# A change to a kernel

A Trainium2 kernel in raw Bass. Each change is traced through the code before it is run; then its result is given, and at the end why.

## The inputs

From the reference program:

~~~python
D_MODEL = 1024
BATCH = 1
SEQ = 1024
DEPTH = 1
MIX_WIDTH = D_MODEL
C_CONV = MIX_WIDTH // 2
CONV_HEADS = 8
C_POOL = MIX_WIDTH - C_CONV
POOL_WINDOWS = (2, 4, 8, 16)
N_POOL_GROUPS = len(POOL_WINDOWS)
POOL_GROUP = C_POOL // N_POOL_GROUPS
CONV_K = 31
D_FF = ((8 * D_MODEL // 3 + 255) // 256) * 256
D_PLE = 256
EPS = 1e-6
kernel_name = "hybrid_conformer_conv_multiscale_pool_block"
_drawn_inputs = setup_inputs
def setup_inputs(seed: int = 0) -> dict:
    key = jax.random.key(seed)
    ks = jax.random.split(key, 20)
    L, D = DEPTH, D_MODEL
    n = lambda k, shape, fan: jax.random.normal(k, shape, jnp.float32) * (fan ** -0.5)
    gain = lambda k, shape: 1.0 + 0.05 * jax.random.normal(k, shape, jnp.float32)
    return {
        "x": jax.random.normal(ks[0], (BATCH, SEQ, D), jnp.float32),
        "p": jax.random.normal(ks[1], (DEPTH, BATCH, SEQ, D_PLE), jnp.float32),
        "g_mix": gain(ks[2], (L, D)),
        "w_in": n(ks[3], (L, D, 2 * C_CONV + C_POOL), D),
        "conv_w": n(ks[4], (L, CONV_K, C_CONV), CONV_K),
        "conv_b": 0.02 * jax.random.normal(ks[5], (L, C_CONV), jnp.float32),
        "ln_g": gain(ks[6], (L, C_CONV)),
        "ln_b": 0.02 * jax.random.normal(ks[7], (L, C_CONV), jnp.float32),
        "pool_w": n(ks[8], (L, N_POOL_GROUPS, POOL_GROUP, POOL_GROUP), POOL_GROUP),
        "pool_scale": gain(ks[9], (L, C_POOL)),
        "w_out": n(ks[10], (L, MIX_WIDTH, D), MIX_WIDTH),
        "g_ffn": gain(ks[11], (L, D)),
        "w_gate_up": n(ks[12], (L, D, 2 * D_FF), D),
        "w_down": n(ks[13], (L, D_FF, D), D_FF),
        "g_ple_gate": gain(ks[14], (L, D)),
        "w_ple_gate": n(ks[15], (L, D, D), D),
        "w_ple_up": n(ks[16], (L, D_PLE, D), D_PLE),
        "g_ple_post": gain(ks[17], (L, D)),
        "g_final": gain(ks[18], (D,)),
    }
def setup_inputs(seed=0):
    import zlib
    import numpy as np
    out = dict(_drawn_inputs(seed))
    spreads = {}
    factors = {'conv_b': 3.937, 'ln_b': 8.0, 'g_ple_gate': 8.0, 'g_ple_post': 3.139}
    for name, (base, spread) in spreads.items():
        noise = np.random.default_rng([zlib.crc32(name.encode()), seed]).standard_normal(out[name].shape)
        drawn = base * np.exp(spread * noise) if base else spread * noise
        out[name] = __import__('jax').numpy.asarray(drawn.astype(out[name].dtype))
    for name, factor in factors.items():
        out[name] = (out[name] * factor).astype(out[name].dtype)
    return out
~~~

## The kernel

This version passes the check below. Parts that the changes do not touch are left out, as marked.

~~~python
import math
from contextlib import ExitStack
import numpy as np
import concourse.bass as bass
from concourse import mybir
F32, F32R, BF16 = mybir.dt.float32, mybir.dt.float32r, mybir.dt.bfloat16
ALU, ACT = mybir.AluOpType, mybir.ActivationFunctionType
P = 128
# ... lines 9 to 14 stand in the diff
                 g_final, out):
    SEQ, D = x.shape[1], x.shape[2]
    C = conv_w.shape[2]
    TAPS = conv_w.shape[1]
    GROUPS = pool_w.shape[1]
# ... lines 20 to 25 stand in the diff
    HALVES = SEQ // BANK
    HT = TT // HALVES
    NCH = F // (2 * P)
    QUADS = F // P
    PAIRS = QUADS // 2
# ... lines 31 to 39 left out
    w_out_v = w_out[0].rearrange("(k p) n -> p k n", p=P)
    w_dn_v = w_down[0].rearrange("(f p) n -> p f n", p=P)
# ... lines 42 to 47 stand in the diff
        place, free_from = {}, [1152]
        assert nc.sbuf_base <= free_from[0]
# ... lines 50 to 55 left out
        def sem(name):
            return ctx.enter_context(nc.semaphore(name))
# ... lines 58 to 61 left out
        act_hi = sb("act_hi", [P, KD, SEQ], F32R)
        act_lo = sb("act_lo", [P, KD, SEQ], F32R)
# ... lines 64 to 67 left out
        raw = sb("raw", [P, 4, 1024])
        raw_b = sb("raw_b", [P, 2, 1024])
# ... lines 70 to 84 left out
        bst = sb("bst", [P, TT, 6])
        mv = sb("mv", [P, TT, 2])
        lrs = sb("lrs", [P, TT])
        ps = ctx.enter_context(nc.psum_tensor("ps", [P, 8, BANK], F32))
        u_bytes = 4 * KC * UW
        gtmp = over("gtmp", [P, 8, BANK], "resid")
        s4 = over("s4", [P, 4, BANK], "resid", u_bytes)
# ... lines 92 to 110 left out
        gcol = cvec[:, 4 * KC:4 * KC + KD]
        def s1(m):
            return (gain[:, 0:BANK] if m == 3 else scr[:, 2, 0:BANK]).rearrange("p (k s) -> p k s", k=4)
# ... lines 114 to 119 stand in the diff
            piece = w[:, 2 * (m % 2):2 * (m % 2) + 2, :].rearrange("p a (b n) -> p (a b) n", n=2 * P)
# ... lines 121 to 125 left out
        gain_in = sem("gain_in")
# ... lines 127 to 129 left out
        raw_in = [sem(f"raw_in{j}") for j in range(2)]
# ... lines 131 to 137 stand in the diff
        w0_step = sem("w0_step")
# ... lines 139 to 141 left out
        xn_ok = sem("xn_ok")
# ... lines 143 to 148 stand in the diff
        ab_ev = sem("ab_ev")
# ... lines 150 to 173 left out
        q_mm = sem("q_mm")
# ... lines 175 to 183 stand in the diff
        silu_ok = sem("silu_ok")
        mix_lo_ok = sem("mix_lo_ok")
        x1_stored = [sem(f"x1_stored{j}") for j in range(4)]
        a21_ok = sem("a21_ok")
        fa_hi = sem("fa_hi")
        fa_lo = sem("fa_lo")
        fs1_ok = sem("fs1_ok")
        fs2_ok = sem("fs2_ok")
        fs3_ok = sem("fs3_ok")
        fs4_ok = sem("fs4_ok")
        fs1_hi = sem("fs1_hi")
        fs2_hi = sem("fs2_hi")
        fs34_hi = sem("fs34_hi")
        fs1_lo = sem("fs1_lo")
# ... lines 198 to 218 left out
        gs1_ok = sem("gs1_ok")
# ... lines 220 to 226 stand in the diff
        e_lo = sem("e_lo")
# ... lines 228 to 246 left out
        N_IN, N_PLE, N_WO = 12, KP, KD
        ROWS = 97
        N_TABLES = 3 + sum(2 << g for g in range(GROUPS))
        GU0 = N_IN + N_PLE + N_WO
# ... lines 251 to 254 left out
        LN_BANK = ((6, 7, 6, 7), (4, 5, 0, 1))
# ... lines 256 to 298 left out
        E_SUM = ((0, 0), (1, 1), (0, 1), (0, 1), (1, 1), (0, 0), (1, 0))
        E_FORM = {1: 0, 2: 1, 4: 2, 5: 3, 6: 4, 7: 5, 3: 6}
# ... lines 301 to 325 left out
        PG_LOAD = {24: 0, 25: 1, 27: 2, 37: 3, 41: 4, 45: 5, 48: 6, 58: 7}
# ... lines 327 to 337 left out
        def xn_place(n):
            return scr[:, n % 2, :]
        def xg_place(t):
            first = 1 + 4 * (t % 2)
# ... lines 342 to 348 left out
        FA, FS = 3 * HT, HT
# ... lines 350 to 396 left out
        def _(sp):
# ... lines 398 to 403 left out
            def load_stripe(j, half, signal):
                first = j * C + half * P
# ... lines 406 to 429 left out
            sp.wait_ge(w_lo, S_B)
            load_cols(w_in_v, 256, C + 256)
            sp.dma_start(raw_b[:, :, :].rearrange("p a (t d) -> p (a t) d", d=DP), p_v).then_inc(rawb_in, DMA)
            sp.dma_start(pw_raw[:, :].rearrange("p (g d) -> p g d", g=GROUPS),
                         pool_w[0].rearrange("g c d -> c g d")).then_inc(rawb_in, DMA)
            sp.wait_ge(w_lo, S_PLE)
            load_cols(w_in_v, 2 * C + 256, 2 * C)
            sp.wait_ge(p_turned, KP)
            sp.dma_start(raw_b[:, :, :], w_pu_v).then_inc(rawb_in, DMA)
            sp.wait_ge(w_lo, S_WOQ)
            load_rows(0, w_out_v[:, 4:6, :])
            load_rows(1, w_out_v[:, 6:8, :])
            for t in range(TT):
                if t == TT - 2:
                    sp.wait_ge(w_lo, S_WOQ + 2)
                    load_rows(1, w_out_v[:, 2:4, :])
                sp.wait_ge(e_ok, t + 1)
                sp.dma_start(e_dram[t], raw_b[:, t % 2, :]).then_inc(e_stored[t % 2], DMA)
            sp.wait_ge(w_lo, S_WOQ + 4)
            load_rows(0, w_out_v[:, 0:2, :])
            for t in range(2):
                sp.wait_ge(e_stored[t], DMA * (TT // 2))
                load_x(t, raw_b[:, t, :])
            sp.wait_ge(taps_done, ops_before(2 * KC - 1) + 2)
            load_gain(g_ffn[0])
            def load_quad(q):
                for col in range(2):
                    sp.dma_start(raw[:, 2 * (q % 2) + col, :].rearrange("p (k n) -> p k n", n=P),
# ... lines 458 to 471 stand in the diff
                for n, form in enumerate((3, 5, 4, 6)):
                    sp.wait_ge(in_s_ok, 4 * j + n + 1)
                    store_in(form, j, in_s[:, form - 3, :])
            def load_step(n):
                pi, i, j = e_step(n)
                if n >= 6:
                    sp.wait_ge(e_lo, 2 * (n - 6) + 2)
# ... lines 479 to 485 stand in the diff
                if i in E_B2:
                    f, d = E_B2[i]
                    if i == 7 or j >= 3:
                        sp.wait_ge(et_ok, t_count(n) - 2 if j >= 3 else PAIRS - 2 + j)
# ... lines 490 to 509 left out
            store_pair(PAIRS - 1)
            for n in range(6, STEPS):
                load_step(n)
# ... lines 513 to 520 stand in the diff
                    if PG_LOAD[n] >= 3:
                        low, diff = pg_rows_read(*divmod(PG_LOAD[n] - 3, 2))
                        sp.wait_ge(pg_lo, low)
# ... lines 524 to 530 left out
            def next_e(t):
                sp.wait_ge(ge_ok, t - 2)
# ... lines 533 to 541 stand in the diff
            store_out(0)
# ... lines 543 to 552 left out
            sp.dma_start(out_v[EVEN_ODD[t - 1]][:, C0], raw[:, 2, C1]).then_inc(out_stored[0], DMA)
# ... lines 554 to 560 left out
        def _(pool):
# ... lines 562 to 568 left out
            def lo(dst, src, hi, done):
                pool.tensor_tensor(dst, src, hi.bitcast(F32), ALU.subtract).then_inc(done, 1)
# ... lines 571 to 578 left out
            pool.memset(raw_b[0:ROWS, 1, 0:P], 1.0).then_inc(ident_ok, 1)
# ... lines 580 to 589 left out
            for half in range(2):
                part = slice(4 * half, 4 * half + 4)
# ... lines 592 to 649 left out
            def window(s):
                g = V_GROUP[s]
                src = wide[:, 3 * (s % 2), :]
                pool.wait_ge(v_ev, s + 1)
                for j in range(g + 1):
# ... lines 655 to 658 left out
                    pool.tensor_tensor(dst[:, HEADPAD:], src[:, HEADPAD:],
                                       src[:, HEADPAD - sh:HEADPAD + SEQ - sh], ALU.add).then_inc(win_step, 1)
                    src = dst
# ... lines 662 to 664 left out
                first = src[:, HEADPAD:HEADPAD + (2 << g)]
                pool.tensor_tensor(first, first, head[:, g, 0:2 << g], ALU.mult).then_inc(head_ok, 1)
# ... lines 667 to 670 left out
                pool.tensor_tensor(scr[:, s % 2, :], src[:, HEADPAD:], scr[:, s % 2, :], ALU.subtract)\
                    .then_inc(pooled_ok, 1)
                pool.wait_ge(pooled_ok, s + 1)
            def pooled_low(s):
# ... lines 675 to 681 stand in the diff
                split_row(raw, 3 - j, ws_hi[:, j, :], ws_lo[:, j, :], S_WOQ + j + 1)
            window(0)
            sum_taps(5)
            ln_rs(2, HT)
# ... lines 686 to 707 left out
            def lo_t12(q):
                pool.wait_ge(t12_hi, q + 1)
                lo(bs_lo[:, 3, :], raw_b[:, 0, :], bs_hi[:, 3, :], t12_lo)
            def lo_b22(q):
                pool.wait_ge(wb22_hi, q + 1)
                lo(wc_lo[:, 2, :], b_block(q, 1, 1), wc_hi[:, 2, :], wb22_lo)
            def lo_t34(q):
# ... lines 715 to 721 stand in the diff
            norm_2(1)
            ln_rs(HT, TT)
# ... lines 724 to 742 left out
                rms(4 * TT + t, e_sq, e_ms, e_rs, t + 1)
# ... lines 744 to 750 stand in the diff
                rms(2 * TT + t, ss_ok, ms_ok, rs_ok, 2 * TT + t + 1)
# ... lines 752 to 773 left out
            pool.tensor_scalar(ss[:, n6:n6 + 1], ss[:, n6:n6 + 1], EPS, None, ALU.add).then_inc(ms_ok, 1)
            pool.wait_ge(ss_ok, 3 * TT + 8)
            pool.tensor_scalar(ss[:, n7:n7 + 1], ss[:, n7:n7 + 1], EPS, None, ALU.add).then_inc(ms_ok, 1)
            pool.wait_ge(ss_ok, 3 * TT + 9)
            pool.wait_ge(ms_ok, 3 * TT + 7)
            pool.tensor_scalar(ss[:, n6:n6 + 1], ss[:, p6:p6 + 1], ss[:, n6:n6 + 1], None, ALU.add).then_inc(ms_ok, 1)
# ... lines 780 to 782 left out
            pool.tensor_scalar(ss[:, n7:n7 + 1], ss[:, p7:p7 + 1], ss[:, n7:n7 + 1], None, ALU.add).then_inc(ms_ok, 1)
            pool.wait_ge(ss_ok, 3 * TT + 11)
            pool.wait_ge(ms_ok, 3 * TT + 10)
            pool.tensor_scalar(ss[:, n7:n7 + 1], ss[:, p7 + 1:p7 + 2], ss[:, n7:n7 + 1], None, ALU.add).then_inc(ms_ok, 1)
# ... lines 787 to 789 left out
        def _(act):
            def copy(dst, src, done, scale=1.0):
                act.activation(dst, src, ACT.Copy, scale=scale).then_inc(done, 1)
# ... lines 793 to 975 left out
                split_row(k, bs_hi[:, k, :], 5 * DMA)
# ... lines 977 to 999 stand in the diff
                    copy(act_hi[:, 0:4, cols], s1(m), fs1_hi)
            def hi_b(q):
                act.wait_ge(gu_in[q % 2], 2 * DMA * (q // 2 + 1))
# ... lines 1003 to 1009 stand in the diff
                copy(dst, raw[:, 2 * (q % 2), :], wb_hi)
            def hi_t12(q):
# ... lines 1012 to 1016 left out
                copy(bs_hi[:, 3, :], raw_b[:, 0, :], t12_hi)
            def hi_t34(q):
                act.wait_ge(t34_ok, 2 * q + 2)
# ... lines 1020 to 1032 stand in the diff
                act.wait_ge(rows_done, 2 * TT)
                cols = slice(lo_ * P, hi_ * P)
                copy(s_form(ws_hi, bs_hi, 6)[:, :, cols], s2[:, :, cols], fs2_hi)
# ... lines 1036 to 1054 left out
            def silu_0(q):
                act.wait_ge(c11_ok, q + 1)
                if q >= 2:
                    act.wait_ge(in_stored[q % 2], DMA * (q // 2))
# ... lines 1059 to 1062 left out
            def silu_1(q):
                act.wait_ge(d_mm, d_done(q, 4))
                if q >= 2:
                    if q % 2:
                        act.wait_ge(in_stored[2], DMA * (q // 2))
# ... lines 1068 to 1087 left out
            def pg_high(n):
# ... lines 1089 to 1095 left out
                if i == 4:
                    low, diff = pg_rows_read(2 if k == 0 else 3, 0 if k in (1, 2) else 1)
                    act.wait_ge(pg_lo, low)
                    act.wait_ge(pg_diff, diff)
                copy(pg_hi_form(i, k), pg_raw_form(i, k), pg_hi)
            def gate_norm(t):
# ... lines 1102 to 1127 stand in the diff
                else:
                    act.wait_ge(ed_mm, 4 * STEPS)
                copy(x_form(4, 0), quarter(odd_bank(m) + 1), fa_hi)
            def sum_high(m, i):
                ready, done = {6: (fs2_ok, fs2_hi), 5: (fs1_ok, fs1_hi), 7: (fs3_ok, fs34_hi), 3: (fs4_ok, fs34_hi)}[i]
                act.wait_ge(ready, FS + m + 1)
# ... lines 1134 to 1169 left out
            def square_half(t, c, at, count):
# ... lines 1171 to 1187 stand in the diff
            form_hi(5)
            form_hi(6)
            hi_b(1)
            square_after(7, 1, 16)
# ... lines 1192 to 1197 left out
            for i in (7, 3):
                act.wait_ge(fs4_ok, 4)
# ... lines 1200 to 1294 left out
            square_out(t - 2)
# ... lines 1296 to 1302 stand in the diff
            sigmoid(3, c22_ok, QUADS + m + 1)
# ... lines 1304 to 1326 left out
        def _(pe):
# ... lines 1328 to 1351 left out
            def turn(t, norm):
                n = norm * TT + t
                for j in range(2):
                    if n < 2 and j == 0:
                        pe.wait_ge(xn_half, n + 1)
                    else:
# ... lines 1358 to 1364 stand in the diff
                            pe.wait_ge(fs4_ok, t // 2)
                    if norm == 2 and j == 0:
                        if t < 2:
                            pe.wait_ge(ed_ok, 24 + 2 * t)
                        elif t % 2 == 0:
                            pe.wait_ge(fs4_ok, FS + t // 2)
                            pe.wait_ge(fa_lo, FA + 3 * (t // 2) - 1)
                        elif t == 3:
                            pe.wait_ge(ed_ok, 28)
                        else:
                            pe.wait_ge(fa_lo, FA + 3 * (t // 2))
                    for q in range(4):
                        k = 4 * j + q
                        ins = pe.transpose(ps[:, turn_bank(norm, t) + j, q * P:(q + 1) * P],
                                           xn_cols(n, k), ident[:, :])
                    ins.then_inc(turned, 1)
# ... lines 1381 to 1386 left out
            pe.wait_ge(gain_in, DMA)
# ... lines 1388 to 1532 left out
            for j in range(4):
                pe.wait_ge(q_lo_ok, j + 1)
                pe.wait_ge(w_lo, S_WOQ + j + 1)
                pair_step(7 - j, j == 0, False)
            pe.wait_ge(mix_lo_ok, KC)
            for j, k in enumerate((2, 3, 0, 1)):
                pe.wait_ge(w_lo, S_WOU + j + 1)
# ... lines 1540 to 1549 left out
            rows_out(3, range(KD), True, True)
# ... lines 1551 to 1554 left out
            rows_out(4, range(4, KD), True, False)
# ... lines 1556 to 1567 stand in the diff
            turn(5, 1)
            pe.wait_ge(rows_added, 12)
            def last_half(d, ks):
                c = slice(d * BANK, (d + 1) * BANK)
# ... lines 1572 to 1576 left out
            last_half(0, range(KD)).then_inc(rows_done, 1)
            last_half(1, range(4))
            turn(6, 1)
            last_half(1, range(4, KD)).then_inc(rows_done, 1)
            def token_half(a, k, odd):
                return a[:, k, :].rearrange("p (m two s) -> p two m s", two=2, s=P)[:, odd]
            def quad_part(q, i):
# ... lines 1584 to 1586 left out
                if i == 1:
                    pe.wait_ge(fa_lo, 11)
# ... lines 1589 to 1599 left out
                if i == 5:
                    pe.wait_ge(fs1_lo, 4)
# ... lines 1602 to 1629 left out
            def step_mm(n, m):
                pi, i, j = e_step(n)
                rows, cols = slice(m * P, (m + 1) * P), slice(0, BANK)
# ... lines 1633 to 1649 left out
            def gate_part(m, i):
# ... lines 1651 to 1671 left out
                if i == 4:
                    pe.wait_ge(fa_lo, FA + 3 * m + 3)
# ... lines 1674 to 1693 left out
        def _(dve):
            def lo(dst, src, hi, done):
                dve.tensor_tensor(dst, src, hi.bitcast(F32), ALU.subtract).then_inc(done, 1)
# ... lines 1697 to 1703 left out
            def normed(t, norm, gains):
                n = norm * TT + t
                if n == 0:
                    dve.wait_ge(gain_ok, 1)
                elif n == 5:
                    dve.wait_ge(gain_ok, 3)
                elif t == 0:
# ... lines 1711 to 1717 stand in the diff
                    ins = dve.scalar_tensor_tensor(out=xn_place(n)[:, c], in0=x_tile(t, norm)[:, c], scalar=rs[:, n:n + 1],
                                                   in1=pair(2)[:, c] if n < 5 else gain[:, c],
                                                   op0=ALU.mult, op1=ALU.mult)
                    if n < 2 and c.start == 0:
                        ins.then_inc(xn_half, 1)
                ins.then_inc(xn_ok, 1)
            dve.memset(raw_b[0:ROWS - 1, 0, :], 0.0).then_inc(const_ok, 1)
            normed(0, 0, 1)
            normed(1, 0, 1)
            def stripe_low(m):
                dve.wait_ge(w_hi, m + 1)
                dve.wait_ge(w_lo, m)
# ... lines 1730 to 1746 left out
            dve.tensor_copy(cvec[:, :], ps[:, 3, 0:4 * KC + KD]).then_inc(const_ok, 1)
# ... lines 1748 to 1761 left out
            even, odd = ps[:, 4, :], ps[:, 5, :]
            last_odd = TAPS - 1 if TAPS % 2 == 0 else TAPS - 2
            def convolve(j, between):
# ... lines 1765 to 1772 left out
                for n, k in enumerate(range(OWN[j], TAPS)):
# ... lines 1774 to 1776 left out
                    dve.scalar_tensor_tensor(out=conv_c if k == last_odd else acc,
# ... lines 1778 to 1780 left out
                                             op0=ALU.mult, op1=ALU.add).then_inc(taps_done, 1)
                    if n in between:
                        between[n]()
# ... lines 1784 to 1798 stand in the diff
                    dve.tensor_scalar(conv_o[:, :, t * P:(t + 1) * P],
                                      ps[:, LN_BANK[t // HT][t % HT], :].rearrange("p (c s) -> p c s", c=KC),
                                      mv[:, t, 0:1], lrs[:, t:t + 1], ALU.subtract, ALU.mult).then_inc(n_ok, 1)
            def mix_low(n):
                h, c = divmod(n, KC)
                at = (slice(None), c, slice(h * BANK, (h + 1) * BANK))
                dve.wait_ge(mix_hi_ok, n + 1)
                lo(act_lo[at], ps[:, SILU_BANK[n], :], act_hi[at], mix_lo_ok)
# ... lines 1807 to 1813 left out
            def add_x(t):
                dve.wait_ge(x_in[t], 2 * DMA)
                if t >= 4:
                    dve.wait_ge(x1_stored[t % 4], DMA)
                    dve.wait_ge(ss_ok, TT + t - 3)
                for d in range(2):
                    dve.wait_ge(rows_done, 2 * t + d + 1)
                    c = slice(d * BANK, (d + 1) * BANK)
                    dve.tensor_tensor(xres[:, t % 4, c], ps[:, WO_BANK[t] + d, :], raw_b[:, t % 2, c], ALU.add)\
                       .then_inc(rows_added, 1)
# ... lines 1824 to 1831 left out
            convolve(4, {13: lambda: ln_stats(range(0, 2)), 19: lambda: ln_scale(range(0, 2)),
                         25: lambda: ln_stats(range(2, 4))})
            convolve(5, {3: lambda: ln_scale(range(2, 4))})
# ... lines 1835 to 1874 stand in the diff
                lo(s_form(ws_lo, bs_lo, 6)[:, :, cols], s2[:, :, cols], s_form(ws_hi, bs_hi, 6)[:, :, cols], fs2_lo)
# ... lines 1876 to 1897 left out
            def c22(q):
                dve.wait_ge(p5_ok, q + 1)
                dve.wait_ge(d_mm, d_done(q, 7))
                dve.tensor_tensor(gtmp[:, 3, :], ps[:, X_BANK[q % 2], :], gtmp[:, 3, :], ALU.add).then_inc(c22_ok, 1)
            def in_0(q):
                dve.wait_ge(u2_ok, q + 1)
                dve.wait_ge(d_mm, d_done(q, 3))
                dve.tensor_tensor(gtmp[:, 2, :], ps[:, Z_BANK[q % 2], :], gtmp[:, 2, :], ALU.add).then_inc(c12_ok, 1)
# ... lines 1906 to 1912 left out
            def in_forms(j):
# ... lines 1914 to 1921 stand in the diff
                dve.tensor_tensor(in_s[:, 0, :], a21_, a22, ALU.add).then_inc(in_s_ok, 1)
                dve.tensor_tensor(in_s[:, 2, :], a11, a21_, ALU.subtract).then_inc(in_s_ok, 1)
                dve.wait_ge(in_s_ok, 4 * j + 1)
# ... lines 1925 to 1939 stand in the diff
            normed(6, 1, 2)
            pair_forms(2)
            even_lo(3)
            add_x(7)
# ... lines 1944 to 1970 left out
            def step_t(n):
# ... lines 1972 to 1976 left out
                dve.tensor_tensor(b_source(n), b_slot(n), other, ALU.subtract).then_inc(et_ok, 1)
            def pg_difference(n):
# ... lines 1979 to 1986 left out
                top, low = pg_row(k, 0), pg_row(k, 1)
# ... lines 1988 to 2002 left out
            def step_sum(pi, m):
                odd, d = E_SUM[pi]
                t = 2 * m + odd
                dve.wait_ge(x_in[t], 3 * DMA)
                dve.wait_ge(ed_mm, 4 * (PAIRS * (pi + 1) - 1) + m + 1)
# ... lines 2008 to 2010 left out
                dve.tensor_tensor(x_, x_, ps[:, E_BANKS[E_SET[pi]][m], :], ALU.add).then_inc(ed_ok, 1)
            def even_low(m):
                for j in range(2):
                    dve.wait_ge(fa_hi, FA + 3 * m + j + 1)
# ... lines 2015 to 2019 left out
            for n in range(3, STEPS):
# ... lines 2021 to 2031 left out
                if n == 6 * PAIRS + 9:
                    even_low(0)
            for m in range(4):
# ... lines 2035 to 2047 stand in the diff
                dve.tensor_tensor(x_sum(5), quarter(b + 1), g_a21, ALU.add).then_inc(fs1_ok, 1)
                dve.wait_ge(fs1_ok, FS + m + 1)
                dve.wait_ge(fs2_lo, 2 + m)
                dve.tensor_tensor(x_sum(6), x_sum(5), quarter(2), ALU.subtract).then_inc(fs2_ok, 1)
            def last_sum(m):
                dve.wait_ge(fs2_ok, FS + m + 1)
                dve.tensor_tensor(x_sum(3), quarter(3), x_sum(6), ALU.subtract).then_inc(fs4_ok, 1)
# ... lines 2055 to 2059 left out
            def odd_low(m):
                dve.wait_ge(fa_hi, FA + 3 * m + 3)
                lo(x_form(4, 1), quarter(odd_bank(m) + 1), x_form(4, 0), fa_lo)
            def gate_11(m):
                dve.wait_ge(p1_ok, QUADS + m + 1)
                dve.wait_ge(pg_mm, g_done(m, 2))
                dve.tensor_tensor(ftmp[:, 0, :], ps[:, gz(m), :], ftmp[:, 0, :], ALU.add).then_inc(c11_ok, 1)
            def gate_22(m):
                dve.wait_ge(p5_ok, QUADS + m + 1)
                dve.wait_ge(pg_mm, g_done(m, 7))
                dve.tensor_tensor(ftmp[:, 3, :], ps[:, gx(m), :], ftmp[:, 3, :], ALU.add).then_inc(c22_ok, 1)
            def gate_12(m):
                dve.wait_ge(u2_ok, QUADS + m + 1)
                dve.wait_ge(pg_mm, g_done(m, 3))
                dve.tensor_tensor(ftmp[:, 1, :], ps[:, gz(m), :], ftmp[:, 1, :], ALU.add).then_inc(c12_ok, 1)
            def gated(t, gates, n, c=slice(0, D)):
# ... lines 2076 to 2081 left out
                dve.wait_ge(ge_ok, n)
                dve.tensor_tensor(x_, x_, g, ALU.add).then_inc(res_ok, 1)
# ... lines 2084 to 2090 stand in the diff
            sums(0)
            last_sum(0)
# ... lines 2093 to 2161 left out
~~~

## The check

Each version is built for the chip and then run in the instruction-level simulator with its race detector on. The run must end, and the outputs must be finite and agree with the reference within bounds. A version can fail by a data race, a semaphore race, a deadlock, NaN or inf, wrong values, a read of memory that it has not written, or a refusal by the build. The simulator fills memory that was never written with NaN and refuses most reads of bytes that still belong to an earlier tile. The race detector takes semaphore waits and drains, with what follows from them, as order. Queue order serves between TensorE's matmuls and transposes, except in the row-tile case below; on another engine it does not order a compute instruction's write after an earlier compute instruction's read, whatever the distance. It also counts as data races, when nothing orders them, two engines on one PSUM bank and 32-partition quadrant, reads included; two matmuls from different row tiles of one tiling mode into one bank and quadrant; and two Pool instructions in which different Q7 cores both read or both write the same 16 partitions, the cores being counted from each operand's start partition. A wait on an engine's compute instruction covers its earlier compute instructions. Most reads of SBUF or PSUM bytes last written under another tensor's name are refused, padding included.

## Change 1, to the kernel above

~~~diff
--- before.py
+++ after.py
@@ -9,6 +9,7 @@
 EPS = 1e-6
 BANK = 512
 HEADPAD = 16
+SQ = 32
 DMA = 16
 def hybrid_block(nc, x, p, g_mix, w_in, conv_w, conv_b, ln_g, ln_b, pool_w, pool_scale, w_out,
                  g_ffn, w_gate_up, w_down, g_ple_gate, w_ple_gate, w_ple_up, g_ple_post,
@@ -20,6 +21,7 @@
     F = w_down.shape[1]
     DP = p.shape[3]
     TT = SEQ // P
+    HT_MIX = 4
     KD = D // P
     KC = C // P
     KP = DP // P
@@ -42,6 +44,7 @@
     w_pg_v = w_ple_gate[0].rearrange("(k p) n -> p k n", p=P)
     w_pu_v = w_ple_up[0].rearrange("(k p) n -> p k n", p=P)
     e_dram = nc.dram_tensor("e_scratch", (TT, P, D), F32, kind="Internal").ap()
+    xn_dram = nc.dram_tensor("xn_scratch", (HT_MIX, P, D), F32, kind="Internal").ap()
     x1_dram = nc.dram_tensor("x1_scratch", (TT, P, D), F32, kind="Internal").ap()
     in_dram = nc.dram_tensor("in_scratch", (7, PAIRS, P, BANK), F32, kind="Internal").ap()
     with ExitStack() as ctx:
@@ -114,6 +117,14 @@
         def a21(m):
             return (gain[:, BANK:2 * BANK] if m == 3 else scr[:, 2, BANK:2 * BANK]).rearrange("p (k s) -> p k s", k=4)
         s2, s3 = wide[:, :, 0:BANK], wide[:, :, BANK:2 * BANK]
+        def turns(n):
+            return 2 * (n if n < TT + HT_MIX else max(n - HT_MIX, TT))
+        def block_turned(t):
+            return raw[:, 2 + t % 2, :]
+        def part(t, j):
+            if t < HT_MIX:
+                return block_turned(t)[:, j * BANK:(j + 1) * BANK].rearrange("p (k s) -> p k s", k=4)
+            return quarter(4 * (t % 2) + j)
         def quarter(bank):
             return ps[:, bank, :].rearrange("p (k s) -> p k s", k=4)
         def cols_of(w, m):
@@ -131,7 +142,6 @@
         rawb_in = sem("rawb_in")
         e_stored = [sem(f"e_stored{j}") for j in range(2)]
         e_in = [sem(f"e_in{j}") for j in range(3)]
-        gfin_in = sem("gfin_in")
         out_stored = [sem(f"out_stored{j}") for j in range(2)]
         ident_ok = sem("ident_ok")
         tables_ok = sem("tables_ok")
@@ -143,6 +153,9 @@
         turned = sem("turned")
         act_hi_ok = sem("act_hi_ok")
         act_lo_ok = sem("act_lo_ok")
+        xn_stored = [sem(f"xn_stored{j}") for j in range(2)]
+        xn_in = [sem(f"xn_in{j}") for j in range(2)]
+        xn_turned = sem("xn_turned")
         w_hi = sem("w_hi")
         w_lo = sem("w_lo")
         ab_mm = sem("ab_mm")
@@ -175,9 +188,7 @@
         q_copied = sem("q_copied")
         q_lo_ok = sem("q_lo_ok")
         lnf_mm = sem("lnf_mm")
-        bn_ok = sem("bn_ok")
-        mv_ok = sem("mv_ok")
-        var_ok = sem("var_ok")
+        stats_ok = sem("stats_ok")
         lrs_ok = sem("lrs_ok")
         n_ok = sem("n_ok")
         lnb_mm = sem("lnb_mm")
@@ -220,7 +231,7 @@
         in0_ok = sem("in0_ok")
         in1_ok = sem("in1_ok")
         in_s_ok = sem("in_s_ok")
-        in_stored = [sem(f"in_stored{n}") for n in range(7)]
+        in_stored = [sem(f"in_stored{n}") for n in range(4)]
         ab_in = [sem(f"ab_in{j}") for j in range(6)]
         et_ok = sem("et_ok")
         e_hi = sem("e_hi")
@@ -458,14 +469,42 @@
                                  w_gu_v[:, :, col * F + q * P:col * F + (q + 1) * P]).then_inc(gu_in[q % 2], DMA)
             sp.wait_ge(w_lo, GU0)
             load_quad(0)
-            load_quad(1)
-            for t in range(TT):
+            def store_xn(t):
+                sp.wait_ge(xn_ok, TT + t + 1)
+                sp.dma_start(xn_dram[t], xn_place(TT + t)).then_inc(xn_stored[t % 2], DMA)
+            def load_xn(t):
+                sp.wait_ge(xn_stored[t % 2], DMA * (t // 2 + 1))
+                for a in range(P // SQ):
+                    src = xn_dram[t].rearrange("(b j) (k a i) -> a j k b i", j=SQ, a=P // SQ, i=SQ)[a]
+                    sp.dma_start(xn_place(TT + t)[a * SQ:(a + 1) * SQ, :].rearrange("j (k b i) -> j k b i", k=KD, i=SQ), src)\
+                      .then_inc(xn_in[t % 2], DMA)
+            def store_x1(t):
                 sp.wait_ge(rows_added, 2 * (t + 1))
                 sp.dma_start(x1_dram[t], xres[:, t % 4, :]).then_inc(x1_stored[t % 4], DMA)
                 if t + 2 < TT:
                     load_x(t + 2, raw_b[:, t % 2, :])
+            store_x1(0)
+            store_x1(1)
+            store_xn(0)
+            store_xn(1)
+            load_xn(0)
+            load_xn(1)
+            store_x1(2)
+            store_x1(3)
+            store_xn(2)
+            load_xn(2)
+            store_xn(3)
+            load_xn(3)
+            store_x1(4)
+            store_x1(5)
+            sp.wait_ge(fs4_ok, 2)
+            sp.wait_ge(fa_lo, 6)
+            sp.wait_ge(fa_hi, 6)
+            load_quad(1)
+            store_x1(6)
+            store_x1(7)
             def store_in(form, j, src):
-                sp.dma_start(in_dram[form, j], src).then_inc(in_stored[form], DMA)
+                sp.dma_start(in_dram[form, j], src).then_inc(in_stored[min(form, 3)], DMA)
             def store_pair(j):
                 sp.wait_ge(in1_ok, 2 * j + 2)
                 store_in(2, j, gate_place(1, 1))
@@ -479,7 +518,7 @@
                 elif n >= 4:
                     sp.wait_ge(d_mm, len(ORDER))
                 if j == 0:
-                    sp.wait_ge(in_stored[E_FORM[i]], DMA * PAIRS)
+                    sp.wait_ge(in_stored[min(E_FORM[i], 3)], DMA * PAIRS * (4 if E_FORM[i] >= 3 else 1))
                 sp.dma_start(a_slot(n), in_dram[E_FORM[i], j]).then_inc(ab_in[n % 6], DMA)
                 f, d = E_B[i]
                 sp.dma_start(b_slot(n), w_dn_v[:, 2 * j + f, d * BANK:(d + 1) * BANK]).then_inc(ab_in[n % 6], DMA)
@@ -513,8 +552,9 @@
                 if n in X_LOAD:
                     t = X_LOAD[n]
                     if t == 0:
-                        for form in range(7):
+                        for form in range(3):
                             sp.wait_ge(in_stored[form], DMA * PAIRS)
+                        sp.wait_ge(in_stored[3], 4 * DMA * PAIRS)
                     sp.dma_start(xres[:, t, :], x1_dram[t]).then_inc(x_in[t], DMA)
                 if n in PG_LOAD:
                     k, r = divmod(PG_LOAD[n], 2)
@@ -533,9 +573,9 @@
                 load_e(t)
             sp.wait_ge(ed_mm, 4 * STEPS)
             load_e(0)
-            sp.dma_start(raw_b[:, 0, :], g_ple_post[0].partition_broadcast(P)).then_inc(gfin_in, DMA)
+            sp.dma_start(raw_b[:, 0, :], g_ple_post[0].partition_broadcast(P)).then_inc(gain_in, DMA)
             load_e(1)
-            sp.dma_start(raw_b[:, 1, :], g_final.partition_broadcast(P)).then_inc(gfin_in, DMA)
+            sp.dma_start(raw_b[:, 1, :], g_final.partition_broadcast(P)).then_inc(gain_in, DMA)
             load_e(2)
             next_e(3)
             next_e(4)
@@ -675,7 +715,7 @@
                 pool.wait_ge(pooled_hi, s + 1)
                 lo(ws_lo[:, s, :], scr[:, s % 2, :], ws_hi[:, s, :], pooled_lo)
             def ln_rs(first, end):
-                pool.wait_ge(var_ok, end)
+                pool.wait_ge(stats_ok, 3 * end)
                 for t in range(first, end):
                     pool.tensor_tensor(lrs[:, t:t + 1], mv[:, t, 1:2], neg_half[:, :], ALU.pow).then_inc(lrs_ok, 1)
             def wo_q(j):
@@ -715,7 +755,7 @@
                 pool.wait_ge(t34_hi, q + 1)
                 if q == 0:
                     pool.wait_ge(fs1_lo, 3)
-                    pool.wait_ge(turned, 4 * TT)
+                    pool.wait_ge(turned, turns(2 * TT))
                 lo(wc_lo[:, 0:2, :].rearrange("p a s -> p (a s)"), raw_b[:, 1, :],
                    wc_hi[:, 0:2, :].rearrange("p a s -> p (a s)"), t34_lo)
             norm_2(0)
@@ -744,7 +784,7 @@
             def times_post(t):
                 pool.wait_ge(e_sq, t + 1)
                 if t == 0:
-                    pool.wait_ge(gfin_in, 2 * DMA)
+                    pool.wait_ge(gain_in, 4 * DMA)
                 e = e_place(t)
                 pool.tensor_tensor(e, e, raw_b[:, 0, :], ALU.mult).then_inc(eg_ok, 1)
             def norm_3(t):
@@ -977,23 +1017,27 @@
             def square_after(t, norm, count):
                 act.wait_ge(rows_added, count)
                 square(t, norm)
-            for t in range(4):
-                square_after(t, 1, 2 * t + 2)
+            square_after(0, 1, 2)
+            square_after(1, 1, 4)
             def form_hi(t):
                 n, m = TT + t, t // 2
                 cols = slice(t * P, (t + 1) * P)
-                act.wait_ge(turned, 2 * n + 1)
+                if t < HT_MIX:
+                    act.wait_ge(xn_turned, t + 1)
+                else:
+                    act.wait_ge(turned, turns(n) + 1)
                 if t % 2 == 0:
-                    copy(act_hi[:, 0:4, cols], quarter(0), fa_hi)
-                    act.wait_ge(turned, 2 * n + 2)
-                    copy(act_hi[:, 4:8, cols], quarter(1), fa_hi)
+                    copy(act_hi[:, 0:4, cols], part(t, 0), fa_hi)
+                    if t >= HT_MIX:
+                        act.wait_ge(turned, turns(n) + 2)
+                    copy(act_hi[:, 4:8, cols], part(t, 1), fa_hi)
                 else:
-                    if m:
+                    if t >= HT_MIX:
                         act.wait_ge(fs3_ok, m)
                         act.wait_ge(fs1_ok, m)
-                    copy(a21(m), quarter(4), a21_ok)
-                    act.wait_ge(turned, 2 * n + 2)
-                    copy(act_hi[:, 4:8, cols], quarter(5), fa_hi)
+                        copy(a21(m), quarter(4), a21_ok)
+                        act.wait_ge(turned, turns(n) + 2)
+                    copy(act_hi[:, 4:8, cols], part(t, 1), fa_hi)
                     if m == 3:
                         hi_b22(0)
                     act.wait_ge(fs1_ok, m + 1)
@@ -1003,7 +1047,7 @@
                 if q >= 2:
                     act.wait_ge(d_mm, d_done(q - 2, 2))
                 elif q:
-                    act.wait_ge(turned, 2 * (TT + 7))
+                    act.wait_ge(turned, turns(TT + 7))
                 else:
                     act.wait_ge(lnb_mm, 2 * KC)
                 dst = bs_hi[:, 2, :] if q % 2 else wa_hi[:, :, :].rearrange("p a s -> p (a s)")
@@ -1020,13 +1064,13 @@
                 if q:
                     act.wait_ge(d_mm, d_done(q - 1, 4))
                 else:
-                    act.wait_ge(turned, 2 * (TT + 7))
+                    act.wait_ge(turned, turns(TT + 7))
                 copy(wc_hi[:, 0:2, :].rearrange("p a s -> p (a s)"), raw_b[:, 1, :], t34_hi)
             def hi_b22(q):
                 if q:
                     act.wait_ge(d_mm, d_done(q - 1, 3))
                 else:
-                    act.wait_ge(turned, 4 * TT)
+                    act.wait_ge(turned, turns(2 * TT))
                 copy(wc_hi[:, 2, :], b_block(q, 1, 1), wb22_hi)
             def hi_s2(lo_, hi_):
                 act.wait_ge(fs2_ok, hi_)
@@ -1102,26 +1146,26 @@
                 n = 2 * TT + t
                 act.wait_ge(rs_ok, n + 1)
                 if t >= 2:
-                    act.wait_ge(turned, 2 * n - 2)
+                    act.wait_ge(turned, turns(n - 1))
                 else:
                     act.wait_ge(et_ok, 3 * PAIRS + 2 * (t + 1))
                 copy(xg_place(t), x_tile(t, 2).rearrange("p (a n) -> p a n", a=2), xn_ok, scale=rs[:, n:n + 1])
             def even_high(m):
                 n = 2 * TT + 2 * m
                 for j in range(2):
-                    act.wait_ge(turned, 2 * n + j + 1)
+                    act.wait_ge(turned, turns(n) + j + 1)
                     if m:
                         act.wait_ge(pg_mm, g_done(m - 1, 1 + j))
                     else:
                         act.wait_ge(et_ok, 3 * PAIRS + 6 + 2 * j)
                     copy(x_form(1 + j, 0), quarter(2 + j), fa_hi)
             def a21_copy(m):
-                act.wait_ge(turned, 2 * (2 * TT + 2 * m + 1) + 1)
+                act.wait_ge(turned, turns(2 * TT + 2 * m + 1) + 1)
                 act.wait_ge(fs1_ok, FS + m)
                 act.wait_ge(fs3_ok, FS + m)
                 copy(g_a21, quarter(odd_bank(m)), a21_ok)
             def odd_high(m):
-                act.wait_ge(turned, 2 * (2 * TT + 2 * m + 1) + 2)
+                act.wait_ge(turned, turns(2 * TT + 2 * m + 1) + 2)
                 if m:
                     act.wait_ge(pg_mm, 7 * m)
                     act.wait_ge(fs1_ok, FS + m + 1)
@@ -1171,17 +1215,19 @@
                 act.wait_ge(ss_ok, count - 1)
                 act.activation(junk[:, c], x_tile(t, 3)[:, c], ACT.Square, accum_out=ss[:, at:at + 1],
                                scale=D ** -0.5).then_inc(ss_ok, 1)
+            form_hi(0)
+            square_after(2, 1, 6)
+            form_hi(1)
+            square_after(3, 1, 8)
             for n in range(KC, 2 * KC):
                 ln_silu(n)
                 if n > KC:
                     mix_high(n - 1)
             mix_high(2 * KC - 1)
-            form_hi(0)
-            form_hi(1)
+            form_hi(2)
             square_after(4, 1, 10)
+            form_hi(3)
             square_after(5, 1, 12)
-            form_hi(2)
-            form_hi(3)
             square_after(6, 1, 14)
             hi_b(0)
             form_hi(4)
@@ -1296,7 +1342,7 @@
             gate_u2(m)
             act.wait_ge(fa_lo, FA + 3 * m + 2)
             act.wait_ge(fs4_ok, FS + m + 1)
-            act.wait_ge(gfin_in, 2 * DMA)
+            act.wait_ge(gain_in, 4 * DMA)
             copy(pair(2), raw_b[:, 1, :], gain_ok)
             sigmoid(0, c11_ok, QUADS + m + 1)
             gate_p5(m)
@@ -1358,7 +1404,7 @@
                         pe.wait_ge(xn_ok, n + 1)
                     if norm == 0 and t >= 2:
                         pe.wait_ge(act_lo_ok, 2 * n + j - 3)
-                    if norm == 1 and t >= 2:
+                    if norm == 1 and t >= HT_MIX + 2:
                         if t % 2:
                             pe.wait_ge(fa_lo, 3 * (t // 2))
                         else:
@@ -1556,12 +1602,8 @@
             pe.wait_ge(rows_added, 8)
             rows_out(5, range(4, KD), True, False)
             pe.wait_ge(mix_lo_ok, 2 * KC)
-            turn(0, 1)
-            turn(1, 1)
             rows_out(4, range(4), False, True)
             rows_out(5, range(4), False, True)
-            turn(2, 1)
-            turn(3, 1)
             pe.wait_ge(rows_added, 10)
             rows_out(6, range(KD), True, True)
             turn(4, 1)
@@ -1711,7 +1753,10 @@
                     dve.wait_ge(gain_in, gains * DMA)
                 dve.wait_ge(rs_ok, n + 1)
                 if n >= 2:
-                    dve.wait_ge(turned, 2 * n - 2)
+                    if TT + 2 <= n < TT + HT_MIX + 2:
+                        dve.wait_ge(xn_turned, n - TT - 1)
+                    else:
+                        dve.wait_ge(turned, turns(n - 1))
                 for c in (slice(0, BANK), slice(BANK, D)) if n < 2 else (slice(0, D),):
                     if n == 0 and c.start:
                         dve.wait_ge(gain_ok, 2)
@@ -1784,15 +1829,16 @@
                 dve.wait_ge(taps_done, before + TAPS - OWN[j])
                 dve.tensor_tensor(conv_c, even, conv_c, ALU.add).then_inc(taps_done, 1)
             def ln_stats(tiles):
+                n, first = len(tiles), tiles[0]
                 for t in tiles:
                     dve.wait_ge(lnf_mm, t + 1)
-                    dve.bn_stats(bst[:, t, :], ps[:, LN_BANK[t // HT][t % HT], :]).then_inc(bn_ok, 1)
+                    dve.bn_stats(bst[:, t, :], ps[:, LN_BANK[t // HT][t % HT], :]).then_inc(stats_ok, 1)
                 for t in tiles:
-                    dve.wait_ge(bn_ok, t + 1)
-                    dve.bn_aggr(mv[:, t, :], bst[:, t, :]).then_inc(mv_ok, 1)
+                    dve.wait_ge(stats_ok, 2 * first + t + 1)
+                    dve.bn_aggr(mv[:, t, :], bst[:, t, :]).then_inc(stats_ok, 1)
                 for t in tiles:
-                    dve.wait_ge(mv_ok, t + 1)
-                    dve.tensor_scalar(mv[:, t, 1:2], mv[:, t, 1:2], EPS, None, ALU.add).then_inc(var_ok, 1)
+                    dve.wait_ge(stats_ok, 2 * first + n + t + 1)
+                    dve.tensor_scalar(mv[:, t, 1:2], mv[:, t, 1:2], EPS, None, ALU.add).then_inc(stats_ok, 1)
             def ln_scale(tiles):
                 for t in tiles:
                     dve.wait_ge(lrs_ok, t + 1)
@@ -1835,40 +1881,48 @@
             convolve(6, {2: mix_low_0, 10: mix_low_2, 18: lambda: q_low(0), 22: lambda: q_low(1),
                          26: lambda: q_low(2)})
             convolve(7, {2: lambda: q_low(3)})
-            add_x(0)
-            add_x(1)
-            ln_stats(range(HT, TT))
-            ln_scale(range(HT, TT))
-            add_x(2)
-            normed(0, 1, 2)
-            normed(1, 1, 2)
-            add_x(3)
-            for n in range(KC, 2 * KC):
-                mix_low(n)
+            def block_turn(t):
+                dve.wait_ge(xn_in[t % 2], P // SQ * DMA * (t // 2 + 1))
+                if t < 2:
+                    dve.wait_ge(w_lo, GU0)
+                else:
+                    dve.wait_ge(fa_hi, 3)
+                    dve.wait_ge(fa_lo, 3)
+                dve.transpose(block_turned(t), xn_place(TT + t)).then_inc(xn_turned, 1)
             def even_lo(m):
                 cols = slice(2 * m * P, (2 * m + 1) * P)
                 for j in range(2):
                     dve.wait_ge(fa_hi, 3 * m + j + 1)
-                    lo(act_lo[:, 4 * j:4 * j + 4, cols], quarter(j), act_hi[:, 4 * j:4 * j + 4, cols], fa_lo)
-            def pair_forms(m):
-                cols, odd = slice(m * P, (m + 1) * P), slice((2 * m + 1) * P, (2 * m + 2) * P)
-                dve.wait_ge(a21_ok, m + 1)
-                if m == 0:
-                    dve.wait_ge(lnb_mm, 2 * KC)
-                dve.tensor_tensor(s3[:, :, cols], quarter(0), a21(m), ALU.subtract).then_inc(fs3_ok, 1)
+                    lo(act_lo[:, 4 * j:4 * j + 4, cols], part(2 * m, j), act_hi[:, 4 * j:4 * j + 4, cols], fa_lo)
+            def pair_sums(m):
+                cols, t = slice(m * P, (m + 1) * P), 2 * m
+                if t < HT_MIX:
+                    dve.wait_ge(xn_turned, t + 2)
+                    low = part(t + 1, 0)
+                else:
+                    dve.wait_ge(a21_ok, m - HT_MIX // 2 + 1)
+                    low = a21(m)
+                dve.tensor_tensor(s3[:, :, cols], part(t, 0), low, ALU.subtract).then_inc(fs3_ok, 1)
                 dve.wait_ge(fa_hi, 3 * m + 3)
                 if m:
                     dve.wait_ge(fs1_lo, m)
-                dve.tensor_tensor(s1(m), quarter(5), a21(m), ALU.add).then_inc(fs1_ok, 1)
+                dve.tensor_tensor(s1(m), part(t + 1, 1), low, ALU.add).then_inc(fs1_ok, 1)
                 dve.wait_ge(fs1_ok, m + 1)
-                dve.tensor_tensor(s2[:, :, cols], s1(m), quarter(0), ALU.subtract).then_inc(fs2_ok, 1)
+                dve.tensor_tensor(s2[:, :, cols], s1(m), part(t, 0), ALU.subtract).then_inc(fs2_ok, 1)
+                if m == 0:
+                    dve.wait_ge(lnb_mm, 2 * KC)
                 dve.wait_ge(fs2_ok, m + 1)
-                dve.tensor_tensor(s4[:, :, cols], quarter(1), s2[:, :, cols], ALU.subtract).then_inc(fs4_ok, 1)
+                dve.tensor_tensor(s4[:, :, cols], part(t, 1), s2[:, :, cols], ALU.subtract).then_inc(fs4_ok, 1)
+            def odd_lo(m):
+                odd = slice((2 * m + 1) * P, (2 * m + 2) * P)
+                lo(act_lo[:, 4:8, odd], part(2 * m + 1, 1), act_hi[:, 4:8, odd], fa_lo)
+                dve.wait_ge(fs1_hi, m + 1)
+                lo(act_lo[:, 0:4, odd], s1(m), act_hi[:, 0:4, odd], fs1_lo)
+            def pair_forms(m):
+                pair_sums(m)
                 if m == 3:
                     s2_lo(3, 4)
-                lo(act_lo[:, 4:8, odd], quarter(5), act_hi[:, 4:8, odd], fa_lo)
-                dve.wait_ge(fs1_hi, m + 1)
-                lo(act_lo[:, 0:4, odd], s1(m), act_hi[:, 0:4, odd], fs1_lo)
+                odd_lo(m)
             def s2_lo(first, end):
                 dve.wait_ge(fs2_hi, 1 if first == 0 else 2)
                 cols = slice(first * P, end * P)
@@ -1914,8 +1968,7 @@
                 dve.wait_ge(in1_ok, 2 * j + 2)
                 dve.wait_ge(in0_ok, 2 * j + 2)
                 if j:
-                    for n in range(3, 7):
-                        dve.wait_ge(in_stored[n], DMA * j)
+                    dve.wait_ge(in_stored[3], 4 * DMA * j)
                 else:
                     dve.wait_ge(fs34_lo, 2)
                 a11, a12, a21_, a22 = gate_place(0, 0), gate_place(1, 0), gate_place(0, 1), gate_place(1, 1)
@@ -1925,15 +1978,30 @@
                 dve.tensor_tensor(in_s[:, 1, :], in_s[:, 0, :], a11, ALU.subtract).then_inc(in_s_ok, 1)
                 dve.wait_ge(in_s_ok, 4 * j + 3)
                 dve.tensor_tensor(in_s[:, 3, :], a12, in_s[:, 1, :], ALU.subtract).then_inc(in_s_ok, 1)
+            add_x(0)
+            add_x(1)
+            normed(0, 1, 2)
+            normed(1, 1, 2)
+            ln_stats(range(HT, TT))
+            block_turn(0)
+            ln_scale(range(HT, TT))
+            add_x(2)
+            block_turn(1)
             even_lo(0)
+            pair_sums(0)
+            add_x(3)
+            odd_lo(0)
             normed(2, 1, 2)
-            pair_forms(0)
+            for n in range(KC, 2 * KC):
+                mix_low(n)
             normed(3, 1, 2)
+            block_turn(2)
+            even_lo(1)
             add_x(4)
+            block_turn(3)
+            pair_forms(1)
+            normed(4, 1, 2)
             add_x(5)
-            even_lo(1)
-            normed(4, 1, 2)
-            pair_forms(1)
             normed(5, 1, 2)
             add_x(6)
             even_lo(2)
@@ -2035,13 +2103,13 @@
                 step_sum(6, m)
             def sums(m):
                 b = odd_bank(m)
-                dve.wait_ge(a21_ok, FS + m + 1)
+                dve.wait_ge(a21_ok, FS - HT_MIX // 2 + m + 1)
                 dve.wait_ge(fs34_lo, 2 + 2 * m)
                 if m == 0:
                     dve.wait_ge(ed_mm, 4 * STEPS)
                     dve.wait_ge(e_lo, 2 * STEPS)
                 dve.tensor_tensor(x_sum(7), quarter(2), g_a21, ALU.subtract).then_inc(fs3_ok, 1)
-                dve.wait_ge(turned, 2 * (2 * TT + 2 * m + 1) + 2)
+                dve.wait_ge(turned, turns(2 * TT + 2 * m + 1) + 2)
                 if m == 0:
                     dve.wait_ge(fa_hi, FA + 3)
                 dve.wait_ge(fs1_lo, FS + m)
@@ -2084,7 +2152,7 @@
             def final(t, c=slice(0, D)):
                 dve.wait_ge(rs_ok, 3 * TT + t + 1)
                 if t == 0:
-                    dve.wait_ge(gfin_in, 2 * DMA)
+                    dve.wait_ge(gain_in, 4 * DMA)
                 x_ = x_tile(t, 3)[:, c]
                 dve.scalar_tensor_tensor(out=x_, in0=x_, scalar=rs[:, 3 * TT + t:3 * TT + t + 1],
                                          in1=raw_b[:, 1, c] if t < TT - 2 else pair(2)[:, c], op0=ALU.mult, op1=ALU.mult).then_inc(fin_ok, 1)
~~~

### Trace

1. Hunks in order.
   - Constants: `SQ = 32`, `HT_MIX = 4`, and DRAM `xn_dram` of 4 x 128 x 1024.
   - Helpers: `turns(n)`, `block_turned(t)` in `raw[:, 2:4]`, and `part(t, j)`.
   - Semaphores: `gfin_in` folds into `gain_in`. `bn_ok`, `mv_ok` and `var_ok` fold into `stats_ok`. `in_stored` shrinks from 7 to 4. `xn_stored`, `xn_in` and `xn_turned` are new.
   - SP: `store_xn`/`load_xn`, a new order of x1 stores, and a later `load_quad(1)`.
   - Waits rewritten on Pool, ACT, PE and DVE. ACT's `form_hi(0..3)` and squares are reordered.
   - PE loses `turn(0..3, 1)`. DVE gains `block_turn`, splits `pair_forms`, and is reordered.

2. Semaphore total. Removed: 1 + 2 + 3 = 6. Added: 2 + 2 + 1 = 5. The count falls by one, so the limit is no nearer.

3. Does the new path give the same layout as the PE transpose? Source index: token 32b+j, feature 128k+32a+i. `load_xn` puts it at partition 32a+j, column 128k+32b+i. The Trainium skill states that the Vector transpose works in separate 32x32 blocks. Swapping j and i in each block gives partition 32a+i, column 128k+32b+j, which is feature p of group k against token s. `part(t, j)` takes columns 512j onward as k = 4j..4j+3. This matches `quarter`.

4. Operand legality. Each load is [32, 8, 4, 32] in DRAM into 32 partitions, with a contiguous last run of 128 bytes and no later SBUF dim stepping partitions. That is four dims on the source side. The Trainium skill does not give a dim limit for a plain DMA; it mentions 4-D shapes. Descriptors are 1024 per DMA over 16 engines, far below 65,535. The transpose is fp32, SBUF to SBUF, with both sizes multiples of 32.

5. DMA ordering. `store_xn(t)` waits `xn_ok` at 9+t. `load_xn(t)` waits `xn_stored[t % 2]` at 16 for t = 0, 1 and 32 for t = 2, 3, so the store has read the slot and DRAM has landed. Four loads add 64 to `xn_in[t % 2]`; `block_turn` waits `P // SQ * DMA * (t // 2 + 1)` = 64, then 128. These are full totals, because the second set is issued only after the slot was reused following the first transpose.

6. Slot reuse in `scr`. `normed` n = 10, 11, 12, 13 waits `xn_turned` 1, 2, 3, 4, the transpose of n-2. n = 8 waits `turns(7)` = 14 and n = 9 waits `turns(8)` = 16, as before. n = 14 waits `turns(13)` = 18, which is `turn(4, 1)` done; n = 15 waits 20. Each closes.

7. `turns` elsewhere. Real increments: 16 in norm 0, 8 in norm 1, then norm 2. `turns(12)` = 16, `turns(15)` = 22, `turns(16)` = 24. `form_hi(4)` waits 17 and 18. `hi_b22(0)` waits 24. `gate_norm` t = 2 has n = 18 and waits `turns(17)` = 26. All agree with the increments.

8. `raw[:, 2:4]`. Could `block_turn(0)` overwrite rows still being split? It waits `w_lo` at `GU0` = 22, the wait that formerly guarded both quad loads. `block_turn(2)` and `(3)` wait `fa_hi` 3 (ACT copies of tiles 0 and 1) and `fa_lo` 3. Queue order on DVE does not cover its own earlier reads, but the third `fa_lo` comes from `odd_lo(0)`, issued after every `pair_sums(0)` read, so the wait covers them all. `load_quad(1)` waits `fs4_ok` 2, `fa_lo` 6 and `fa_hi` 6, which covers the second pair in the same way.

9. Early writes to `act_hi`. `form_hi(0)` now precedes the second-half `mix_high`. It writes token columns 0..127; the second half is 512..1023. `rows_out(0)` has read tile 0 before `add_x(0)` passes `rows_done`, and `xn_turned` carries that to ACT. Tiles 1 to 3 follow likewise. The `act_lo` writes come after the corresponding `add_x` on DVE.

10. The moved `lnb_mm` wait. It stood before `s3` and now stands before `s4`, so `s3`, `s1` and `s2` can precede the last back-turn. `s3` and `s2` lie in `wide`, `s1(0)` in `scr[:, 2]`, and `s4` over `resid`. Pool's windows use `wide`; their results feed the mix before `rows_done`. The place of `conv_o` is not printed, so nothing shows it in `wide`. This remains an unseen line, not a finding.

11. Deadlock walk.
   - ACT: squares 0 and 1, `form_hi(0)`, square 2, `form_hi(1)`, square 3, then `ln_silu`.
   - DVE: `add_x` 0 and 1, `normed` 0 and 1, `ln_stats`, `block_turn(0)`, `ln_scale`, `add_x(2)`, `block_turn(1)`, `even_lo(0)`, `pair_sums(0)`, `add_x(3)`.
   - Pool runs `norm_2(0)` and `norm_2(1)` before `ln_rs(HT, TT)`, which suits the earlier `normed`.
   - `pair_sums(0)` waits `lnb_mm` 8 before `add_x(3)`. Does PE need `rows_added` 8 first? That wait is followed directly by `rows_out(5...)` and `mix_lo_ok` 8, which itself needs the back-turns, so they lie before it.
   - `form_hi(1)` needs `fs1_ok` 1; DVE gives it after `fa_hi` 3, which ACT has already issued.

12. Second pair. SP's `store_x1(2)` and `(3)` need `rows_added` 8, then `store_xn(2)`. DVE runs `normed(2)`, `mix_low`, `normed(3)` and `block_turn(2)`, and `even_lo(1)` waits on ACT's `form_hi(2)`. `add_x(4)` releases square 4, then `form_hi(3)` answers `pair_forms(1)`. `load_x(6)` and `load_x(7)` come in `store_x1(4)` and `(5)`, before SP waits on `fs4_ok`. No cycle appears.

13. `xres` reuse. `add_x(4)` overwrites `xres[0]`, read by `normed(0, 1)`. DVE has since waited `xn_turned` 1, a later DVE instruction. Tiles 5 to 7 are covered by `xn_turned` 2, 3 and 4 in the same manner.

14. PSUM after the removed turns. Lost with them: `xn_ok` 9..12, `fs4_ok` 1 and `fa_lo` 3. `turn(4, 1)` and `turn(5, 1)` now first use banks 0, 1, 4, 5 after LN. `mix_lo_ok` 8 on PE follows `ln_scale` on DVE, and the `SILU_BANK` reads end in it. Tiles 6 and 7 keep `fs4_ok` 3 and `fa_lo` 9.

15. Merged counters. `stats_ok`: groups 0-1, 2-3, 4-7; the waits `2 * first + t + 1` and `2 * first + n + t + 1` equal the running totals, and Pool waits 6, 12 and 24. All increments are DVE's. `in_stored[3]`: `in_forms(j)` waits 64j, exactly what has been issued; the loads wait 64 x 11 = 704. `a21_ok`: pairs 2 and 3 give 1 and 2; `sums(m)` waits 3+m. `gain_in` at 64 fits two earlier gains plus two; the first loads are partly left out, but `gains` of 2 waits 32.

16. Forecast: no printed line shows a fault. The riskiest accesses are the reuse of `raw[:, 2:4]`, closed by `dve.wait_ge(fa_lo, 3)` and `sp.wait_ge(fa_lo, 6)`, and the early `s3`/`s1` writes, whose neighbours are partly unseen. The four-dim load is a small build risk. A pass is expected.

Verdict before the run: it passes the check (chance of passing: 77 in 100).

### Result

The version passed the check. It also gave the right result on a Trainium2 chip.

## Why change 1 passed

A near version deadlocked:

~~~text
DeadlockException: Deadlock detected!
simulate(): machine quiescent with 14 timeline(s) still parked — deadlock:
  Core 0: DVE waits for ACT, ACT waits for DVE.
  Core 0: DVE is stuck at I-10264 (EventSemaphore, just before kernel.py:2111): a21_ok (Sem181) is 3 and must be >= 5. ACT I-2862 (Activation, kernel.py:832) would add 1, but comes 21 instructions after I-2826, where ACT is stuck; 2 more instructions would add to it.
  Core 0: ACT is stuck at I-2826 (Activation, kernel.py:832): fs2_ok (Sem185) is 4 and must be >= 5. DVE I-10273 (TensorTensor,
~~~

From that version to this one:

~~~diff
--- before.py
+++ after.py
@@ -2104,5 +2104,5 @@
             def sums(m):
                 b = odd_bank(m)
-                dve.wait_ge(a21_ok, FS + m + 1)
+                dve.wait_ge(a21_ok, FS - HT_MIX // 2 + m + 1)
                 dve.wait_ge(fs34_lo, 2 + 2 * m)
                 if m == 0:
~~~

The easiest place to break is the count on `a21_ok`. Tiles 0 to 3 no longer go through PE and PSUM, so `form_hi` copies with `copy(a21(m), quarter(4), a21_ok)` only when `t >= HT_MIX` and `t` is odd. That is t = 5 and 7, two increments where the old code made four. `a21_copy` adds four more, six in all.

`FS` is `HT`, 8 // 2 = 4. The passing line `dve.wait_ge(a21_ok, FS - HT_MIX // 2 + m + 1)` therefore waits 3, 4, 5, 6, exactly the totals after each `a21_copy(m)`. The line also still covers the read of `g_a21`.

The near version kept `FS + m + 1`, which is 5 at m = 0. Its message says that `a21_ok` "is 3 and must be >= 5": two early copies and `a21_copy(0)`. The next increment lies behind ACT, parked on `fs2_ok` "4 and must be >= 5". That fifth `fs2_ok` is likely the one in the same `sums(0)`, behind DVE's wait, so the circle closes. At m = 3 the old wait would need 8 of 6 (not run).

The rule is from the code: a threshold counts the increments issued, so removing producers moves every later threshold. `pair_sums` was moved too, with `m - HT_MIX // 2 + 1`.

The trace in hindsight. Step 15 decided it: "pairs 2 and 3 give 1 and 2; sums(m) waits 3+m" is the very count that the near version had wrong. Its other totals hold on recount: 6, 12 and 24 on `stats_ok`, 704 = 16 x 11 x 4 on `in_stored[3]`. The 64 on `gain_in` fits the printed waits, but its first loads are partly left out, so it cannot be fully recounted here.



Steps 10 and 11 rested partly on left-out lines: the place of `conv_o`, and where PE issues the back-turns. The pass settles both doubts for the checker's run, as well as the four-dim load of step 4, which built. The chip's right result agrees.

To carry over. When a change drops some of a semaphore's increments, recount every later wait on that semaphore, including those in a distant phase that reach it through an offset such as `FS + m + 1`.
